# A change to a kernel

A Trainium2 kernel in raw Bass. Each change is traced through the code before it is run; then its result is given, and at the end why.

## The inputs

From the reference program:

~~~python
D_MODEL = 1024
BATCH = 1
SEQ = 256
DEPTH = 2
EPS = 1e-6
HEAD_DIM = 64
ATT_HEADS = 4
ATT_WIDTH = ATT_HEADS * HEAD_DIM
DILATED_PATTERNS = ((128, 1), (512, 4), (2048, 16))
ATT_BLOCK = 128
REL_BUCKETS = 32
REL_MAX_DISTANCE = 2048
GLA_HEADS = 4
GLA_DK = 64
GLA_DV = 128
GLA_RANK = 16
GLA_TAU = 16.0
GLA_CHUNK = 64
CONV_CH = 256
CONV_WIDTH = 3
MIX_WIDTH = ATT_WIDTH + GLA_HEADS * GLA_DV + CONV_CH
SPLIT_SIZES = (ATT_WIDTH, ATT_WIDTH, ATT_WIDTH,
               GLA_HEADS * GLA_DK, GLA_HEADS * GLA_DK,
               GLA_HEADS * GLA_DV, GLA_HEADS * GLA_DV,
               GLA_RANK,
               CONV_CH, CONV_CH, CONV_CH)
IN_COLS = 3 * ATT_WIDTH + 2 * GLA_HEADS * GLA_DK + 2 * GLA_HEADS * GLA_DV + GLA_RANK + 3 * CONV_CH
FFN_DENSE = 2816
N_EXPERTS = 8
TOP_K = 2
FFN_EXPERT = 3584
N_DENSE = (DEPTH + 1) // 2
N_MOE = DEPTH // 2
kernel_name = "hybrid_dilated_gla_shortconv_moe"
_drawn_inputs = setup_inputs
def setup_inputs(seed: int = 0) -> dict:
    key = jax.random.key(seed)
    ks = jax.random.split(key, 20)
    f32 = jnp.float32
    def nrm(k, shape, fan_in):
        return jax.random.normal(k, shape, f32) * fan_in ** -0.5
    def gain(k, shape):
        return 1.0 + 0.02 * jax.random.normal(k, shape, f32)
    return {
        "x": jax.random.normal(ks[0], (BATCH, SEQ, D_MODEL), f32),
        "w_mix_in": nrm(ks[1], (DEPTH, D_MODEL, IN_COLS), D_MODEL),
        "w_mix_out": nrm(ks[2], (DEPTH, MIX_WIDTH, D_MODEL), MIX_WIDTH),
        "g_mix": gain(ks[3], (DEPTH, D_MODEL)),
        "rel_bias": 0.2 * jax.random.normal(ks[4], (REL_BUCKETS, ATT_HEADS), f32),
        "gla_w_gate": nrm(ks[5], (DEPTH, GLA_RANK, GLA_HEADS * GLA_DK), GLA_RANK),
        "gla_b_gate": 0.1 * jax.random.normal(ks[6], (DEPTH, GLA_HEADS * GLA_DK), f32),
        "gla_g_norm": gain(ks[7], (DEPTH, GLA_DV)),
        "conv_w": nrm(ks[8], (DEPTH, CONV_WIDTH, CONV_CH), CONV_WIDTH),
        "g_ffn": gain(ks[9], (DEPTH, D_MODEL)),
        "ffn_w1": nrm(ks[10], (N_DENSE, D_MODEL, FFN_DENSE), D_MODEL),
        "ffn_w3": nrm(ks[11], (N_DENSE, D_MODEL, FFN_DENSE), D_MODEL),
        "ffn_w2": nrm(ks[12], (N_DENSE, FFN_DENSE, D_MODEL), FFN_DENSE),
        "moe_router": nrm(ks[13], (N_MOE, D_MODEL, N_EXPERTS), D_MODEL),
        "moe_w1": nrm(ks[14], (N_MOE, N_EXPERTS, D_MODEL, FFN_EXPERT), D_MODEL),
        "moe_w3": nrm(ks[15], (N_MOE, N_EXPERTS, D_MODEL, FFN_EXPERT), D_MODEL),
        "moe_w2": nrm(ks[16], (N_MOE, N_EXPERTS, FFN_EXPERT, D_MODEL), FFN_EXPERT),
        "g_final": gain(ks[17], (D_MODEL,)),
    }
def setup_inputs(seed=0):
    import zlib
    import numpy as np
    out = dict(_drawn_inputs(seed))
    spreads = {}
    factors = {}
    for name, (base, spread) in spreads.items():
        noise = np.random.default_rng([zlib.crc32(name.encode()), seed]).standard_normal(out[name].shape)
        drawn = base * np.exp(spread * noise) if base else spread * noise
        out[name] = __import__('jax').numpy.asarray(drawn.astype(out[name].dtype))
    for name, factor in factors.items():
        out[name] = (out[name] * factor).astype(out[name].dtype)
    return out
~~~

## The kernel

This version passes the check below. Parts that the changes do not touch are left out, as marked.

~~~python
from contextlib import ExitStack
import numpy as np
import concourse.bass as bass
from concourse import mybir
F32 = mybir.dt.float32
F32R = mybir.dt.float32r
I32 = mybir.dt.int32
U8 = mybir.dt.uint8
ALU = mybir.AluOpType
ACT = mybir.ActivationFunctionType
AX = mybir.AxisListType.X
ds = bass.ds
P = 128
D = 1024
SEQ = 256
NT = SEQ // P
KD = D // P
EPS = 1e-6
DEPTH = 2
HD = 64
NH = 4
DV = 128
RANK = 16
CONV = 256
EXPERTS = 8
F_DENSE = 2816
F_EXPERT = 3584
FC = 512
BLOCK = 2048
LEVELS = 7
GROUPS = 3
CAP = 32 * GROUPS
LIGHT = GROUPS - 1
LIGHT_PLACES = (1, EXPERTS - 1)
# ... lines 35 to 41 stand in the diff
DILATED_PATTERNS = ((128, 1), (512, 4), (2048, 16))
REL_BUCKETS = 32
REL_MAX_DISTANCE = 2048
C_AQ, C_AK, C_AV = 0, 256, 512
C_GQ, C_GK, C_GV, C_GR = 768, 1024, 1280, 1792
C_LR, C_IN, C_B, C_C = 2304, 2320, 2576, 2832
MIX_IN = [(C_AV, 256, 0, 8),
          (C_GR, 512, 0, 4), (C_GR, 512, 4, 4),
          (C_LR, 272, 0, 4), (C_LR, 272, 4, 4),
          (C_AQ, 512, 0, 4), (C_AQ, 512, 4, 4),
          (C_GV, 512, 0, 4), (C_GV, 512, 4, 4),
          (C_GQ, 512, 0, 4), (C_GQ, 512, 4, 4),
          (C_B, 512, 0, 4), (C_B, 512, 4, 4)]
OUT_ROWS = [0, 768, 256, 512]
N_IN = len(MIX_IN)
N_MIX = N_IN + len(OUT_ROWS)
DENSE_FULL = F_DENSE // FC
HALF = F_DENSE - DENSE_FULL * FC
N_DENSE_BLOCKS = 6 * DENSE_FULL + 3
BASE = [0, N_MIX + N_DENSE_BLOCKS]
DENSE0 = N_MIX
MOE0 = BASE[1] + N_MIX
SLOTS = 6
RAW_FIXED = 3
K_ID, K_IOTA, K_DOWN = 0, P, 2 * P
K_SLOT = K_DOWN + 16
K_LEV = K_SLOT + GROUPS + 1
K_COLS = K_LEV + 9 * P
def block_size(n):
    m = n - BASE[1] if n >= BASE[1] else n
    if m < N_IN:
        return MIX_IN[m][1] * MIX_IN[m][3]
    return BLOCK
def raw_plan():
    slot, use, before, count, last = {}, {}, {}, [0] * SLOTS, [None] * SLOTS
    for n in range(MOE0):
        m = n - BASE[1] if n >= BASE[1] else n
        s = (m + 1) % RAW_FIXED if m < N_MIX else (m - N_MIX) % SLOTS
        slot[n], before[n] = s, last[s]
        count[s] += 1
        use[n], last[s] = count[s], n
    return slot, use, before
def shape_constants():
    c = np.zeros((P, K_COLS), np.float32)
    c[:, K_ID:K_ID + P] = np.eye(P)
    s, t = np.meshgrid(np.arange(P), np.arange(P), indexing="ij")
    masks = np.zeros((P, LEVELS * P), np.int32)
    for level in range(LEVELS):
        half = 1 << level
        mid = t // (2 * half) * (2 * half) + half
        between = np.where(t >= mid, (s >= mid) & (s <= t), (s > t) & (s < mid))
        c[:, K_LEV + level * P:K_LEV + (level + 1) * P] = between
        masks[:, level * P:(level + 1) * P] = (s // (2 * half) == t // (2 * half)) & (s < mid) & (t >= mid)
    c[:, K_LEV + 7 * P:K_LEV + 8 * P] = s > t
    c[:, K_LEV + 8 * P:K_LEV + 9 * P] = s <= t
    c[:, K_IOTA:K_IOTA + P] = np.arange(P)
    c[:, K_DOWN:K_DOWN + 16] = np.tile(np.arange(EXPERTS, 0, -1), 2)
    c[:, K_SLOT:K_SLOT + GROUPS] = 32 * np.arange(GROUPS) + (np.arange(P) % 32)[:, None]
    onehot = np.zeros((REL_BUCKETS + 1, 512), np.float32)
    dist = 255 - np.arange(512)
    exact = REL_BUCKETS // 2
    d = np.maximum(dist, 0)
    ratio = np.log(np.maximum(d, 1).astype(np.float32) / exact) / np.float32(np.log(REL_MAX_DISTANCE / exact))
    large = np.minimum(exact + (ratio * (REL_BUCKETS - exact)).astype(np.int32), REL_BUCKETS - 1)
    onehot[np.where(d < exact, d, large), np.arange(512)] = 1.0
    held = sum(((dist >= 0) & (dist % dil == 0) & (dist // dil <= win // dil)).astype(np.int32)
               for win, dil in DILATED_PATTERNS)
    onehot[REL_BUCKETS] = np.where(held > 0, np.log(np.maximum(held, 1)), FAR)
    return c, masks, onehot
def trunk(nc, x_in, w_mix_in, w_mix_out, g_mix, rel_bias, gla_w_gate, gla_b_gate, gla_g_norm, conv_w,
          g_ffn, ffn_w1, ffn_w3, ffn_w2, moe_router, moe_w1, moe_w3, moe_w2, g_final, moe_w1_end, moe_w3_end,
          consts_in, masks_in, onehot_in, out):
    raw_slot, raw_use, raw_before = raw_plan()
    ctx = ExitStack()
    with ctx:
        at = [(nc.sbuf_base + 31) // 32 * 32]
        def place(name, cols, dt=F32, offset=None):
            size = 1 if dt == U8 else 4
            where = at[0] if offset is None else offset
            t = nc.alloc_sbuf_tensor_at(name, [P, cols], dt, offset=where)
            if offset is None:
                at[0] += (cols * size + 31) // 32 * 32
            return t
        raw_at = at[0]
        raw = [place(f"raw{i}", BLOCK) for i in range(RAW_FIXED)]
        w_at = [at[0], at[0] + SLOTS * 4 * BLOCK]
        whi = [place(f"whi{i}", BLOCK, F32R) for i in range(SLOTS)]
        wlo = [place(f"wlo{i}", BLOCK, F32R) for i in range(SLOTS)]
        x = place("x", NT * D)
        h_at = at[0]
        h = place("h", NT * D)
        f_at = at[0]
        f_hi = place("f_hi", KD * SEQ, F32R)
        f_lo = place("f_lo", KD * SEQ, F32R)
# ... lines 136 to 141 stand in the diff
        router = place("router", 16 * KD, F32R)
        arena = at[0]
        gv = place("gv", NT * NH * DV, offset=h_at)
        gr = place("gr", NT * NH * DV, offset=h_at + 4096)
        g_row_at = at[0]
        g_row = place("g_row", D)
        ffn_arena = at[0]
        qT = place("qT", 512)
        kT = place("kT", 512)
        pt_tail = place("pt_tail", 512)
        av = place("av", 512)
        bias0 = place("bias0", NH * P)
        bias1 = place("bias1", NH * 2 * P)
        qk_tail = place("qk_tail", 512)
        prob0 = place("prob0", NH * P)
        prob1 = place("prob1", NH * 2 * P)
        gqT = place("gqT", 512)
        gkT = place("gkT", 512)
        log_lo = place("log_lo", 512, F32R)
        decay = place("decay", 512)
        scores = place("scores", 1024)
        cross_at = at[0]
        cross = place("cross", 512)
        cin = place("cin", 512)
        cy = place("cy", 512)
        glr = place("glr", 256)
        w_gate = place("w_gate", 512)
        mix_end = at[0]
        base = {t: o for t, o in (("qT", ffn_arena), ("bias0", ffn_arena + 4 * 2048))}
        pT = place("pT", 1536, offset=base["qT"])
        mixed = [place(f"mixed{i}", 512, offset=base["bias0"] + 2048 * i) for i in range(3)]
        decays = [decay, place("decay_b", 512, offset=base["bias0"] + 2048 * 3)]
        log_hi = place("log_hi", 512, F32R, offset=cross_at)
        setup_sums = place("setup_sums", 9 * P, offset=base["qT"])
        go = place("go", 1024, offset=base["bias0"] + 4 * 2048)
        z_a = place("z_a", 512, offset=base["bias0"] + 4 * 2048 + 3 * 2048 + 4 * 2048)
        z_b = place("z_b", 512, offset=base["bias0"] + 4 * 2048 + 3 * 2048 + 5 * 2048)
        log_a = place("log_a", 512, offset=base["bias0"] + 4 * 2048 + 3 * 2048 + 5 * 2048)
        setup_hot = place("setup_hot", 512, offset=base["bias0"] + 4 * 2048)
        setup_rel = place("setup_rel", 8, offset=base["bias0"] + 5 * 2048)
        setup_bias = place("setup_bias", 512, offset=base["bias0"] + 4 * 2048 + 3 * 2048)
        warm = place("warm", 512, F32R, offset=base["bias0"] + 9 * 2048)
        setup_masks = place("setup_masks", LEVELS * P, I32, offset=base["bias0"] + 4 * 2048 + 3 * 2048 + 4 * 2048)
        setup_router = place("setup_router", 64, offset=base["bias0"] + 5 * 2048 + 256)
        at[0] = ffn_arena
        raw += [place(f"raw{i}", BLOCK) for i in range(RAW_FIXED, SLOTS)]
        gate_out = [place(f"gate_out{i}", FC) for i in range(2)]
        gT_at = at[0]
        gT_hi = [place(f"gT_hi{i}", FC, F32R) for i in range(2)]
        gT_lo = [place(f"gT_lo{i}", FC, F32R) for i in range(2)]
# ... lines 192 to 207 stand in the diff
        ring_at += [ffn_arena + 8192 * i for i in range(RING - 15)]
        ring = [place(f"ring{i}", BLOCK, offset=ring_at[i]) for i in range(RING)]
        assert max(mix_end, dense_end, moe_end) <= nc.sbuf_usable_end, (mix_end, dense_end, moe_end)
        xn_hi = place("xn_hi", NT * D, F32R, offset=f_at)
        xn_lo = place("xn_lo", NT * D, F32R, offset=f_at + 4 * NT * D)
        sq, ms, rs = small[:, 0:2], small[:, 2:4], small[:, 4:6]
        sq8, ms8, rs8 = small[:, 8:16], small[:, 16:24], small[:, 24:32]
        top, neg, rsum, rinv = small[:, 32:40], small[:, 40:48], small[:, 48:56], small[:, 56:64]
        power = small[:, 64:72]
        conv_k = small[:, 72:84]
        gnorm = small[:, 84:86]
        logit = small[:, 88:104]
        hot1, hot2, key, second = small[:, 104:120], small[:, 120:136], small[:, 136:152], small[:, 152:168]
        m1, m2, r1, r2 = small[:, 168:170], small[:, 170:172], small[:, 172:174], small[:, 174:176]
        gdiff, gexp, g1, g2 = small[:, 176:178], small[:, 178:180], small[:, 180:182], small[:, 182:184]
        chosen = nc.alloc_sbuf_tensor_at("chosen", [P, 16], F32R, offset=router_at + 256)
        router_parts = router[:].rearrange("p (k i e) -> p k i e", k=KD, i=2)
        router_whole = setup_router[:].rearrange("p (k e) -> p k e", k=KD)
        small2 = nc.alloc_sbuf_tensor_at("small2", [P, 64], F32, offset=max(mix_end, dense_end, moe_end))
        assert max(mix_end, dense_end, moe_end) + 64 * 4 + 512 + 64 + 32 <= nc.sbuf_usable_end
        gates, place1, most = small2[:, 0:16], small2[:, 16:32], small2[:, 48:49]
        most_int = nc.alloc_sbuf_tensor_at("most_int", [P, 8], I32, offset=max(mix_end, dense_end, moe_end) + 256)
        order = nc.alloc_sbuf_tensor_at("order", [P, 8], I32, offset=max(mix_end, dense_end, moe_end) + 256 + 32)
        versus = nc.alloc_sbuf_tensor_at("versus", [P, 64], F32, offset=router_at)[:, 0:49]
        counts, load, rank = small[:, 8:16], small[:, 16:24], small[:, 24:32]
        limit = small[:, 32:40]
        ones = nc.alloc_sbuf_tensor_at("ones", [P, P], F32, offset=max(mix_end, dense_end, moe_end) + 320)
        psum = ctx.enter_context(nc.psum_tensor("psum", [P, 8 * 512], F32))
        bank = [psum[:, 512 * i:512 * (i + 1)] for i in range(8)]
        bias_dram = nc.dram_tensor("bias_by_distance", [P, NH * 512], F32).ap()
        bias_once = nc.dram_tensor("bias_once", [NH, 512], F32).ap()
        def sem(name):
            return ctx.enter_context(nc.semaphore(name))
        raw_full = [sem(f"raw_full{i}") for i in range(SLOTS)]
        hi_ready, lo_ready, block_used = sem("hi_ready"), sem("lo_ready"), sem("block_used")
        raw_first, hi_first, lo_first = sem("raw_first"), sem("hi_first"), sem("lo_first")
        bias_spread, out_half = sem("bias_spread"), sem("out_half")
        warm_set, g_ps = sem("warm_set"), sem("g_ps")
        x_loaded = [sem(f"x_loaded{t}") for t in range(NT)]
        consts_loaded, tables_loaded, params_loaded = sem("consts_loaded"), sem("tables_loaded"), sem("params_loaded")
        hot_loaded, first_gains, gains_loaded = sem("hot_loaded"), sem("first_gains"), sem("gains_loaded")
        gate_loaded = sem("gate_loaded")
        bias_ps, bias_sb, bias_stored, bias_loaded = (sem(n) for n in ("bias_ps", "bias_sb", "bias_stored", "bias_loaded"))
        ones_set, power_set, router_split = sem("ones_set"), sem("power_set"), sem("router_split")
        masks_set, c_ps, c_sb, sums_set = sem("masks_set"), sem("c_ps"), sem("c_sb"), sem("sums_set")
        x_ready, squares, means, roots, h_ready = (sem(n) for n in ("x_ready", "squares", "means", "roots", "h_ready"))
        hT_ps, hT_hi, hT_ready = sem("hT_ps"), sem("hT_hi"), sem("hT_ready")
        q_ps, glr_ps, gq_ps, z_ps = (sem(n) for n in ("q_ps", "glr_ps", "gq_ps", "z_ps"))
        qk_sb, glr_sb, cin_sb, gqk_sb, av_sb, ln_sb = (sem(n) for n in ("qk_sb", "glr_sb", "cin_sb", "gqk_sb", "av_sb", "ln_sb"))
        log_ready, log_cast, log_split = sem("log_ready"), sem("log_cast"), sem("log_split")
        e_ps, decay_sb, level_sb, s_ps, s_sb = (sem(n) for n in ("e_ps", "decay_sb", "level_sb", "s_ps", "s_sb"))
        att_ps, logits_sb, top_sb, exp_sb, prob_ready = (sem(n) for n in ("att_ps", "logits_sb", "top_sb", "exp_sb", "prob_ready"))
        pT_ps, pT_sb, atto_ps = sem("pT_ps"), sem("pT_sb"), sem("atto_ps")
        gv_ps, gv_sb, gr_ps, gr_sb, gr_silu = (sem(n) for n in ("gv_ps", "gv_sb", "gr_ps", "gr_sb", "gr_silu"))
        conv_sb, o_ps, sq8_sb, ms8_sb, rs8_sb, go_sb, go_ps, out_ps = (
            sem(n) for n in ("conv_sb", "o_ps", "sq8_sb", "ms8_sb", "rs8_sb", "go_sb", "go_ps", "out_ps"))
        mix_hi, mix_ready = sem("mix_hi"), sem("mix_ready")
        h1_ps, h3_ps, silu_sb, g_ready, gT_ps, gT_h, gT_ready, y_ps = (
            sem(n) for n in ("h1_ps", "h3_ps", "silu_sb", "g_ready", "gT_ps", "gT_h", "gT_ready", "y_ps"))
        logit_ps, gdiff_sb, gexp_sb, chosen_sb, place_ps, place_sb, count_sb, xn_h, xn_ready = (
            sem(n) for n in ("logit_ps", "gdiff_sb", "gexp_sb", "chosen_sb", "place_ps", "place_sb", "count_sb", "xn_h", "xn_ready"))
        moe_full = [sem(f"moe_full{i}") for i in range(RING)]
        moe_used, e_silu, e_g, e_gT = (sem(n) for n in ("moe_used", "e_silu", "e_g", "e_gT"))
        pick_sb, xe_ps, xe_act, xe_dve, pickT_sb = (
            sem(n) for n in ("pick_sb", "xe_ps", "xe_act", "xe_dve", "pickT_sb"))
        diag_sb, rows_ps = sem("diag_sb"), sem("rows_ps")
        counts_ps, counts_sb = sem("counts_ps"), sem("counts_sb")
        down_end, last_back = sem("down_end"), sem("last_back")
        y_sb, y_split, back_ps, added = (sem(n) for n in ("y_sb", "y_split", "back_ps", "added"))
        rel_set = sem("rel_set")
        act_step, dve_step = sem("act_step"), sem("dve_step")
        stored = sem("stored")
        def ident():
            return consts[:, K_ID:K_ID + P]
        def halves(tile_, i):
            return tile_.rearrange("p (n two h) -> p n two h", two=2, h=1 << i)
        def level_banks(n):
            o = 512 * (4, 2)[n % 2]
            return psum[:, o:o + 1024]
        def quarter(f, j, t):
            return f[:, 4 * j * SEQ:4 * (j + 1) * SEQ].rearrange("p (k s) -> p k s", k=4)[:, :, t * P:(t + 1) * P]
# ... lines 289 to 291 left out
        def blocks_done(sweep, p, turn=0):
            return PER_EXPERT * turn + (RING + PER_SWEEP * sweep + 2 * 4 + p + 1)
        def y_count(sweep, e, turn=0):
            return turn + ((EXPERTS + 1) * sweep + e)
        def groups(sweep, p):
            return LIGHT if p in LIGHT_PLACES and sweep == 0 else GROUPS
# ... lines 298 to 309 left out
        def ring_slot(f):
            return f % RING
        def fills(f):
            return f // RING + 1
        def places_at(p):
            return 4 if p % 2 == 0 and p < EXPERTS - 2 else 2
        def rows_at(p):
            return xe[1 if p and p % 2 == 0 else 0]
        def gathering(sweep, p):
            return (EXPERTS // 2 + 1) * sweep + (p + 2) // 2
        def two_rows(first, n, i):
            two = psum[:, 512 * first:512 * (first + n)].rearrange("p (b c) -> p b c", b=n)[:, :, 0:4 * CAP]
            return two.rearrange("p b (k c) -> p b k c", k=2)[:, :, :, CAP * i:CAP * (i + 1)]
# ... lines 323 to 329 left out
        def _(sp):
# ... lines 331 to 341 left out
            def mixer(l):
                b = BASE[l]
                w = ktiles(w_mix_in[l])
                for i, (c, nc_, k, nk) in enumerate(MIX_IN):
# ... lines 346 to 356 left out
                for i, r in enumerate(OUT_ROWS):
                    fill(b + N_IN + i, ktiles(wo[r:r + 2 * P, :]), 2, D)
            def dense_chunk(c, turn):
                n = DENSE0 + 6 * c
                cols = ds(turn * FC + c * FC, FC)
                for i, w in enumerate((ffn_w1, ffn_w3)):
# ... lines 363 to 366 left out
                for k in range(2):
                    rows = ffn_w2[0][ds(turn * FC + (c * FC + 2 * P * k), 2 * P), :]
                    fill(n + 4 + k, ktiles(rows), 2, D, turn, 6)
            def free_slot(f, turn):
                slot = ring_slot(f)
                if f < RING and slot < RAW_FIXED:
# ... lines 373 to 375 left out
                elif f < RING:
                    sp.wait_ge(go_ps, 4)
                return ring[slot], f + 1
            def load_up(f, who, turn, j, some=None):
                nk = 1 if j < STEPS - 1 else 2
                for b in some or range(KD // nk):
                    to, until = free_slot(f + b, turn)
                    for i, (w, end) in enumerate(((moe_w1, moe_w1_end), (moe_w3, moe_w3_end))):
# ... lines 384 to 390 left out
            def load_down(f, who, turn, j):
                w = moe_w2[0].rearrange("e (n p k) d -> n p e k d", p=P, k=2)
                for b in range(QUARTER[j] // 64):
                    to, until = free_slot(f + b, turn)
                    for k in range(2):
                        src = w[4 * j + b, :, ds(who, 1), k, :].rearrange("p e d -> p (e d)")
                        sp.dma_start(to[:, D * k:D * (k + 1)], src
# ... lines 398 to 424 left out
            for t in range(NT):
                sp.dma_start(x[:, t * D:(t + 1) * D], x_in[0, t * P:(t + 1) * P, :]).then_inc(x_loaded[t], 16)
# ... lines 427 to 434 left out
            for i, w in enumerate((ffn_w1, ffn_w3)):
                fill(n + i, ktiles(w[0])[:, :, DENSE_FULL * FC:], KD, HALF)
            fill(n + 2, ktiles(ffn_w2[0][DENSE_FULL * FC:, :]), 2, D)
# ... lines 438 to 440 left out
            count = sp.value_load(most_int[0:1, 0:1], min_val=0, max_val=SEQ)
            with sp.If(count > CAP):
# ... lines 443 to 445 left out
            for t in range(NT):
                sp.wait_ge(h_ready, 8 + t + 1)
                sp.dma_start(out[0, t * P:(t + 1) * P, :], h[:, t * D:(t + 1) * D]).then_inc(stored, 16)
            sp.wait_ge(stored, 16 * NT)
        @block.gpsimd
        def _(pool):
            def gains(row):
                pool.dma_start(g_row[:], bass.AP(tensor=row.tensor, offset=row.offset, ap=[[0, P], [1, D]])
# ... lines 454 to 458 left out
            def bias_tiles(l):
                for i, (tile_, n) in enumerate(((bias0, P), (bias1, 2 * P))):
                    src = bass.AP(tensor=bias_dram.tensor, offset=255 - P * i, ap=[[NH * 512 - 1, P], [512, NH], [1, n]])
# ... lines 462 to 474 left out
            pool.dma_start(setup_router[:].rearrange("p (k e) -> p k e", k=KD),
# ... lines 476 to 481 left out
            pool.dma_start(bias_dram, bass.AP(tensor=bias_once.tensor, offset=bias_once.offset, ap=[[0, P], [1, NH * 512]])
# ... lines 483 to 509 left out
            count = pool.value_load(most_int[0:1, 0:1], min_val=0, max_val=SEQ)
            with pool.If(count > CAP):
# ... lines 512 to 515 left out
        def _(act):
# ... lines 517 to 524 left out
            def norm_squares(i, t):
                act.wait_ge(x_ready, 2 * (i - 1) + t + 1) if i else act.wait_ge(x_loaded[t], 16)
                nc.scalar.activation(h[:, t * D:(t + 1) * D], x[:, t * D:(t + 1) * D], ACT.Square,
                                     accum_out=sq[:, t:t + 1]).then_inc(squares, 1)
                act.wait_ge(squares, 2 * i + t + 1)
                nc.scalar.activation(ms[:, t:t + 1], sq[:, t:t + 1], ACT.Copy, scale=1.0 / D, bias=EPS).then_inc(means, 1)
# ... lines 531 to 677 left out
            def gathered(sweep, p):
                v = gathering(sweep, p)
                act.wait_ge(xe_ps, 2 * v + 1)
                if p in (-1, EXPERTS - 2):
                    nc.scalar.copy(xe[0][:, 0:4 * CAP], bank[3 if p < 0 else 0][:, 0:4 * CAP]).then_inc(xe_act, 1)
                    return
                for i in range(2):
                    to = xe[i][:, 0:4 * CAP].rearrange("p (b k c) -> p b k c", b=2, k=2)
                    ins = nc.scalar.copy(to, two_rows(0, 2, i))
                ins.then_inc(xe_act, 1)
            def expert(sweep, e, turn=0, last=False):
                for j, p in enumerate((-1, 7, 19, 27)):
                    silu(sweep, j, p, e, turn, groups(sweep, e))
                if last:
                    n = groups(sweep, e) - 1
                    act.wait_ge(down_end, sweep + 1)
                    nc.scalar.copy(y_hi[:, 0:256 * n], bank[6][:, 0:256 * n]).then_inc(y_sb, 1)
                    act.wait_ge(moe_used, blocks_done(sweep, PER_EXPERT * e + 33))
                    nc.scalar.copy(y_hi[:, 256 * n:256 * (n + 1)], bank[7][:, 0:256]).then_inc(y_sb, 1)
# ... lines 697 to 701 left out
                nc.scalar.copy(rows_of(y_hi, n), down_rows(n)).then_inc(y_sb, 1)
# ... lines 703 to 732 left out
            for t in range(NT):
                nc.scalar.copy(xn_hi[:, t * D:(t + 1) * D], h[:, t * D:(t + 1) * D]).then_inc(xn_h, 1)
# ... lines 735 to 740 left out
            count = act.value_load(most_int[0:1, 0:1], min_val=0, max_val=SEQ)
            with act.If(count > CAP):
# ... lines 743 to 747 left out
        def _(dve):
# ... lines 749 to 762 left out
            def norm_row(i, t):
                dve.wait_ge(roots, 2 * i + t + 1)
                if i == 0:
                    dve.wait_ge(g_ps, 1)
                    nc.vector.scalar_tensor_tensor(h[:, t * D:(t + 1) * D], psum[:, 6 * 512:8 * 512], rs[:, t:t + 1],
                                                   x[:, t * D:(t + 1) * D], ALU.mult, ALU.mult).then_inc(h_ready, 1)
                    return
                dve.wait_ge(gains_loaded, 16 * i)
                nc.vector.scalar_tensor_tensor(h[:, t * D:(t + 1) * D], x[:, t * D:(t + 1) * D], rs[:, t:t + 1],
# ... lines 772 to 781 left out
            def mixer(l):
# ... lines 783 to 911 left out
                for t in range(NT):
                    for j in range(2):
# ... lines 914 to 917 left out
                        o = D * t + 512 * j
# ... lines 919 to 934 left out
            def dense_chunk(c, turn=0):
# ... lines 936 to 947 left out
                else:
# ... lines 949 to 952 left out
                    for t in range(NT):
                        dve.wait_ge(y_ps, c + 1) if t == 0 else dve.wait_ge(block_used, BASE[1])
                        for j in range(2):
                            o = D * t + 512 * j
# ... lines 957 to 969 left out
            def pick_rows(*experts):
                for i, who in enumerate(experts):
                    for t in range(NT):
                        a = CAP * (2 * t + i)
                        ins = nc.vector.tensor_scalar(pick[:, a:a + CAP], consts[:, K_IOTA:K_IOTA + CAP],
                                                      place1[:, ds(who + EXPERTS * t, 1)], None, ALU.is_equal)
                ins.then_inc(pick_sb, 1)
            def gathered(sweep, p):
                v = gathering(sweep, p)
                if p in (-1, EXPERTS - 2):
                    dve.wait_ge(xe_ps, 2 * v + 2)
                    nc.vector.tensor_copy(xe[0][:, 4 * CAP:8 * CAP], bank[4 if p < 0 else 1][:, 0:4 * CAP]
# ... lines 982 to 984 left out
                for i in range(2):
                    to = xe[i][:, 4 * CAP:8 * CAP].rearrange("p (b k c) -> p b k c", b=2, k=2)
                    ins = nc.vector.tensor_copy(to, two_rows(2, 2, i))
                ins.then_inc(xe_dve, 1)
            def route():
# ... lines 990 to 1019 left out
                for t in range(NT):
                    rest(xn_lo[:, D * t:D * (t + 1)], h[:, D * t:D * (t + 1)], xn_hi[:, D * t:D * (t + 1)], xn_h, t + 1,
# ... lines 1022 to 1024 left out
                nc.vector.tensor_copy(ones_r[:], ones[:])
# ... lines 1026 to 1040 left out
            def order_experts():
# ... lines 1042 to 1062 left out
                link(nc.vector.tensor_scalar(limit, rank, float(n - 2), -32.0 * (GROUPS - LIGHT), ALU.is_ge, ALU.mult))
                link(nc.vector.tensor_scalar(limit, limit, float(CAP), None, ALU.add))
                link(nc.vector.tensor_tensor(load, counts, limit, ALU.subtract))
                link(nc.vector.tensor_reduce(most, load, AX, ALU.max))
                nc.vector.tensor_scalar(most_int[:, 0:1], most, float(CAP), None, ALU.add).then_inc(count_sb, 1)
            def mult(sweep, j, e, turn):
# ... lines 1069 to 1073 left out
                for o, n in ((0, rows_ * q),) if j < STEPS - 1 else tuple((256 * g, q) for g in range(rows_)):
                    a = o * q // 256
                    ins = nc.vector.transpose(gT[j % 2][:, a:a + n].rearrange("p (b k s) -> p b k s", k=2, s=32),
                                              gate[j % 2][:, o:o + n].rearrange("p (b c k) -> p b k c", c=32, k=2))
                ins.then_inc(e_gT, 1)
            def spread_places(who):
                for t in range(NT):
                    ins = nc.vector.tensor_scalar(diag[:, P * t:P * (t + 1)], ident(),
                                                  place1[:, ds(who + EXPERTS * t, 1)], None, ALU.mult)
                ins.then_inc(diag_sb, 1)
            def picks_turned(sweep, e, v):
                dve.wait_ge(rows_ps, v + 1)
                for g in range(groups(sweep, e)):
                    ins = nc.vector.tensor_scalar(pickT[:, SEQ * g:SEQ * (g + 1)], bank[places_at(e)][:, 0:SEQ],
# ... lines 1088 to 1091 left out
            def expert(sweep, e, turn=0, last=False):
# ... lines 1093 to 1107 left out
                if last:
                    n = 256 * (groups(sweep, e) - 1)
                    rest(y_lo[:, 0:n], bank[6][:, 0:n], y_hi[:, 0:n], y_sb, y_count(sweep, e) + 1, y_split)
                    rest(y_lo[:, n:n + 256], bank[7][:, 0:256], y_hi[:, n:n + 256], y_sb, y_count(sweep, e) + 2, y_split)
                else:
                    n = groups(sweep, e)
                    rest(rows_of(y_lo, n), down_rows(n), rows_of(y_hi, n), y_sb, y_count(sweep, e, turn) + 1, y_split)
                if not last:
                    dve.wait_ge(back_ps, turn + ((EXPERTS - 1) * sweep + e + 1))
                for t in range(NT):
# ... lines 1118 to 1122 left out
                    old = x[:, t * D:(t + 1) * D].rearrange("p (q c) -> p q c", q=4)
# ... lines 1124 to 1131 left out
            def sweep_experts(sweep):
                if sweep:
                    for t in range(NT):
                        to = place1[:, EXPERTS * t:EXPERTS * (t + 1)]
                        link(nc.vector.tensor_tensor(to, to, limit, ALU.subtract) if sweep == 1 else
                             nc.vector.tensor_scalar(to, to, -float(CAP), None, ALU.add))
# ... lines 1138 to 1149 left out
            nc.vector.memset(small2[:, 56:57], 0.0).then_inc(moe_used, RING)
# ... lines 1151 to 1187 left out
            count = dve.value_load(most_int[0:1, 0:1], min_val=0, max_val=SEQ)
            with dve.If(count > CAP):
# ... lines 1190 to 1197 left out
        def _(pe):
# ... lines 1199 to 1206 left out
            def rows(k, t):
                o = k * SEQ + t * P
                return f_hi[:, o:o + P], f_lo[:, o:o + P]
            def feats(k):
                return f_hi[:, k * SEQ:(k + 1) * SEQ], f_lo[:, k * SEQ:(k + 1) * SEQ]
            def turn_rows(i, t):
                pe.wait_ge(h_ready, 2 * i + t + 1)
                for k in range(KD):
                    ins = pe.transpose(bank[2 * t + k // 4][:, k % 4 * P:(k % 4 + 1) * P],
                                       h[:, t * D + k * P:t * D + (k + 1) * P], ident())
                    if k % 4 == 3:
                        ins.then_inc(hT_ps, 1)
            def by_feature(blocks, cols, outs, free=True):
                ks = [(n, k) for n, nk in blocks for k in range(nk)]
                for i, (bk, at_, c, signal) in enumerate(outs):
                    for j, (n, k) in enumerate(ks):
# ... lines 1223 to 1226 left out
                        ins = split3(bank[bk][:, at_:at_ + SEQ], w_hi, w_lo, f_h, f_l, j == 0, j == len(ks) - 1)
# ... lines 1228 to 1245 left out
            def by_token(blocks, cols, t, bk, at_, signal):
                ks = [(n, k) for n, nk in blocks for k in range(nk)]
                for j, (n, k) in enumerate(ks):
# ... lines 1249 to 1273 left out
            def first_values():
                def part(t, ks, f, w, first=False, last=False):
                    for k in ks:
                        ins = mm(bank[5][:, 256 * t:256 * (t + 1)], f[:, k * SEQ + t * P:k * SEQ + (t + 1) * P],
                                 w[:, 256 * k:256 * (k + 1)], start=first and k == 0, stop=last and k == KD - 1,
# ... lines 1279 to 1292 left out
                for t in range(NT):
                    pe.wait_ge(hT_hi, 2 * t + 2)
                    part(t, range(4, KD), f_hi, whi[0])
                    part(t, range(4, KD), f_hi, wlo[0])
                for t in range(NT):
                    pe.wait_ge(hT_ready, 2 * t + 2)
                    ins = part(t, range(KD), f_lo, whi[0], last=True)
# ... lines 1300 to 1302 left out
            def mixer(l):
# ... lines 1304 to 1313 left out
                by_feature([(b + 3, 4), (b + 4, 4)], 272,
                           [(2, 0, 0, glr_ps), (3, 0, RANK, None), (3, SEQ, RANK + P, None)])
                by_feature([(b + 5, 4), (b + 6, 4)], 512,
                           [(0, 0, 0, None), (0, SEQ, P, q_ps), (1, 0, 2 * P, None), (1, SEQ, 3 * P, None)])
# ... lines 1318 to 1327 left out
                for t in range(NT):
                    n = P * (t + 1)
                    for i in range(NH):
                        off, pr = head(i)
                        bk = ((0, 3), (1, 2))[t][i % 2]
                        ins = mm(bank[bk][:, pr * n:(pr + 1) * n], qT[off:off + HD, pr * SEQ + t * P:pr * SEQ + (t + 1) * P],
                                 kT[off:off + HD, pr * SEQ:pr * SEQ + n], start=True, stop=True)
# ... lines 1335 to 1338 left out
                def decay_sums(pair):
                    if pair:
                        pe.wait_ge(decay_sb, 8 * l + 2 * pair)
                    for pr in range(2):
                        for t in range(NT):
                            o = bank[6 + pr][:, t * SEQ:(t + 1) * SEQ].rearrange("p (two t) -> p two t", two=2)
# ... lines 1345 to 1351 left out
                by_feature(qk_gates, 512, [(4, 0, 0, None), (4, SEQ, P, gq_ps)], free=False)
# ... lines 1353 to 1356 left out
                by_feature(qk_gates, 512, [(5, 0, 2 * P, None), (5, SEQ, 3 * P, None)])
# ... lines 1358 to 1365 left out
                def level(n):
# ... lines 1367 to 1378 left out
                    for pr in range(2):
                        for t in range(NT if i < LEVELS else 1):
                            for odd in range(2):
# ... lines 1382 to 1384 left out
                                o = pr * SEQ
# ... lines 1386 to 1389 left out
                def conv_part(out_, half):
                    n = b + 11 + half
                    pe.wait_ge(lo_ready, n + 1)
                    bk, at_ = 1, SEQ * (out_ % 2)
                    c = (2 * P, 3 * P, 0, P)[out_]
                    for k in range(4):
                        w_hi, w_lo = weights(n, k, 512, c, c + P)
                        f_h, f_l = feats(4 * half + k)
                        ins = split3(bank[bk][:, at_:at_ + SEQ], w_hi, w_lo, f_h, f_l, half == 0 and k == 0,
# ... lines 1399 to 1403 left out
                def project(j, t, ks=(0, 1)):
# ... lines 1405 to 1407 left out
                    for k in ks:
                        for half in range(2):
                            w_hi, w_lo = weights(n, k, D, 512 * half, 512 * (half + 1))
# ... lines 1411 to 1419 left out
                def attend():
                    pe.wait_ge(pT_sb, 3 * l + 3)
                    for i in range(NH):
# ... lines 1423 to 1425 left out
                        o = bank[0][off:off + HD, pr * SEQ:(pr + 1) * SEQ]
                        mm(o[:, 0:P], values(0), pT[:, i * P:(i + 1) * P], start=True, stop=True)
                        mm(o[:, P:SEQ], values(0), pT[:, 512 + i * P:512 + (i + 1) * P], start=True, stop=False)
                        ins = mm(o[:, P:SEQ], values(1), pT[:, 1024 + i * P:1024 + (i + 1) * P], start=False, stop=True)
# ... lines 1430 to 1508 left out
            def down(y0, g_h, g_l, blocks, first, final, ready, v, signal):
                pe.wait_ge(ready, v)
                k0 = 0
                for i, (w, v_) in enumerate(blocks):
                    pe.wait_ge(lo_ready, v_)
                    for k in range(2):
                        for half in range(2):
                            o = k * D + 512 * half
# ... lines 1517 to 1569 left out
            def gather(v, first):
                def part(k, xn, t, start, stop):
                    a = t * D + k * P
                    return mm(bank[first + k // 4][:, k % 4 * CAP:(k % 4 + 1) * CAP], xn[:, a:a + P],
                              pick[:, 2 * CAP * t:2 * CAP * t + CAP], start=start, stop=stop, skip_group_check=True)
                pe.wait_ge(pick_sb, v + 1)
                for k in range(KD):
                    for t in range(NT):
                        part(k, xn_hi, t, k % 4 == 0 and t == 0, False)
                for t in range(NT):
                    pe.wait_ge(xn_ready, t + 1)
                    for k in range(KD):
# ... lines 1582 to 1584 left out
            def gather_two(v, done):
                pe.wait_ge(pick_sb, v + 1)
                for k in range(KD):
# ... lines 1588 to 1591 left out
                    for t in range(NT):
                        for xn in (xn_hi, xn_lo):
                            a = t * D + k * P
                            ins = mm(bank[k // 2][:, 2 * CAP * (k % 2):2 * CAP * (k % 2 + 1)], xn[:, a:a + P],
                                     pick[:, 2 * CAP * t:2 * CAP * (t + 1)], start=t == 0 and xn is xn_hi,
                                     stop=t == NT - 1 and xn is xn_lo)
                ins.then_inc(xe_ps, 1)
            def turn_places(v, bk):
                pe.wait_ge(diag_sb, v + 1)
                mm(bank[bk][:, 0:SEQ], ones_r[:], diag[:], start=True, stop=True).then_inc(rows_ps, 1)
            def arrived(f, turn):
                pe.wait_ge(moe_full[ring_slot(f)], 32 * fills(f))
            def e_up(j, f, turn, rows_, some, n=GROUPS):
                q = QUARTER[j]
                nk = 1 if j < STEPS - 1 else 2
                for b in some:
                    w = ring[ring_slot(f + b)][:].rearrange("p (i k c) -> p k i c", k=nk, i=2)
                    arrived(f + b, turn)
                    for kk in range(nk):
                        k = nk * b + kk
                        for g in range(n):
                            for t in range(4):
                                o = 32 * t
                                ins = mm(banks(j, n)[o:o + 32, g, 0:2 * q].rearrange("p (i b c) -> p i b c", i=2, c=64),
                                         rows_[:, k * CAP + 32 * g:k * CAP + 32 * (g + 1)],
                                         w[:, kk, :, :].rearrange("p i (b t c) -> p i b t c", t=4, c=64)[:, :, :, t, :],
                                         start=k == 0, stop=k == KD - 1)
                    ins.then_inc(moe_used, 1)
            def e_down(sweep, j, f, e, turn, count):
# ... lines 1621 to 1623 left out
                for n in range(tiles):
# ... lines 1625 to 1627 left out
                    for g in range(count):
                        a = q_ * g + 32 * n
                        bk, at_ = down_place(g, count)
                        for q in range(4):
                            o = 1024 * (n % 2) + 256 * q
                            ins = mm(bank[bk][32 * q:32 * (q + 1), at_:at_ + 256],
                                     gT[j % 2][:, a:a + 32], w[:, o:o + 256], start=j == 0 and n == 0 and at_ == 0,
# ... lines 1635 to 1637 left out
            def last_down(sweep, f, e):
# ... lines 1639 to 1642 left out
                def group(b, g):
                    bk, at_ = down_place(g, count)
                    w = ring[ring_slot(f + b)]
                    for k in range(2):
                        a = QUARTER[j] * g + 32 * (2 * b + k)
                        for q in range(4):
                            o = 1024 * k + 256 * q
                            ins = mm(bank[bk][32 * q:32 * (q + 1), at_:at_ + 256],
                                     gT[j % 2][:, a:a + 32], w[:, o:o + 256], start=False, stop=b == blocks - 1 and k == 1,
# ... lines 1652 to 1660 left out
            def back(t, g, first, at_, n=GROUPS):
                for part in (y_hi, y_lo):
                    for q in range(4):
                        a = SEQ * g + t * P
                        ins = mm(bank[first + q][:, at_:at_ + 256], pickT[32 * q:32 * (q + 1), a:a + P],
                                 part[32 * q:32 * (q + 1), 256 * g:256 * (g + 1)], start=g == 0 and part is y_hi,
                                 stop=g == n - 1 and part is y_lo)
# ... lines 1668 to 1740 left out
            for t in range(NT):
# ... lines 1742 to 1745 left out
                for k in range(KD):
# ... lines 1747 to 1750 left out
                for k in range(KD):
                    if k % 4 == 0:
                        pe.wait_ge(hT_ready, 12 + 2 * t + k // 4 + 1)
                    ins = mm(o[:, 0:8], rows(k, t)[1], router[:, 16 * k:16 * k + 8], start=False, stop=k == KD - 1)
# ... lines 1755 to 1769 left out
            count = pe.value_load(most_int[0:1, 0:1], min_val=0, max_val=SEQ)
            with pe.If(count > CAP):
                for sweep in range(1, SWEEPS):
                    sweep_experts(sweep)
_OUT_SHAPE = (1, SEQ, D)
def kernel(x, w_mix_in, w_mix_out, g_mix, rel_bias, gla_w_gate, gla_b_gate, gla_g_norm, conv_w, g_ffn,
# ... lines 1776 to 1783 left out
    given.update(conv_w=taps, gla_g_norm=np.asarray(gla_g_norm).T)
    for name in ("moe_w1", "moe_w3"):
        end = np.asarray(given[name])[0, :, :, 4 * sum(QUARTER[:-1]):]
        given[name + "_end"] = end.reshape(EXPERTS, KD // 2, 2, P, -1).transpose(0, 1, 3, 2, 4).reshape(
            EXPERTS, KD // 2, P, -1)
    c, m, o = shape_constants()
    given.update(shape_consts=c, shape_masks=m, shape_buckets=o)
# ... lines 1791 to 1800 left out
~~~

## The check

Each version is built for the chip and then run in the instruction-level simulator with its race detector on. The run must end, and the outputs must be finite and agree with the reference within bounds. A version can fail by a data race, a semaphore race, a deadlock, NaN or inf, wrong values, a read of memory that it has not written, or a refusal by the build. The simulator fills memory that was never written with NaN and refuses most reads of bytes that still belong to an earlier tile.

## Change 1, to the kernel above

~~~diff
--- before.py
+++ after.py
@@ -35,7 +35,7 @@
 SWEEPS = -(-(SEQ - 32 * LIGHT) // CAP) + 1
 QUARTER = [256, 256, 256, 128]
 STEPS = len(QUARTER)
-RING = 18
+RING = 19
 PER_EXPERT = 42
 PER_SWEEP = PER_EXPERT * EXPERTS
 FAR = -1.0e30
@@ -136,6 +136,7 @@
         consts = place("consts", K_COLS - 9 * P)
         sums_at = at[0]
         sums = place("sums", 9 * P, F32R)
+        masks_at = at[0]
         masks = place("masks", LEVELS * P, U8)
         small = place("small", 224)
         router_at = at[0]
@@ -192,16 +193,18 @@
         dense_end = at[0]
         at[0] = ffn_arena
         at[0] += (RING - 15) * 4 * BLOCK
-        xe = [place("xe0", KD * CAP), place("xe1", KD * CAP, offset=g_row_at)]
+        xe = [place("xe0", KD * CAP, offset=sums_at + 4 * 2 * NT * CAP), place("xe1", KD * CAP, offset=g_row_at)]
+        gate_at = at[0]
         gate = [place(f"gate{i}", GROUPS * 256) for i in range(2)]
-        gT = [place(f"gT{i}", GROUPS * 256, offset=o) for i, o in enumerate((at[0], h_at))]
+        gT_at = at[0]
+        gT = [place(f"gT{i}", GROUPS * 256, offset=o) for i, o in enumerate((gT_at, h_at))]
         at[0] += 4 * GROUPS * 256
-        y_hi = place("y_hi", GROUPS * 256, F32R)
-        y_lo = place("y_lo", GROUPS * 256, F32R, offset=h_at + 4 * D)
-        pickT = place("pickT", GROUPS * SEQ, F32R)
-        diag = place("diag", SEQ, F32R)
+        y_hi = place("y_hi", GROUPS * 256, F32R, offset=gate_at + 4 * GROUPS * 256)
+        y_lo = place("y_lo", GROUPS * 256, F32R, offset=gT_at)
+        pickT = place("pickT", GROUPS * SEQ, F32R, offset=h_at + 4 * D)
+        diag = place("diag", SEQ, F32R, offset=h_at + 4 * D + 4 * GROUPS * SEQ)
         pick = place("pick", 2 * NT * CAP, F32R, offset=sums_at)
-        ones_r = place("ones_r", P, F32R, offset=sums_at + 4 * 2 * NT * CAP)
+        ones_r = place("ones_r", P, F32R, offset=masks_at)
         moe_end = at[0]
         ring_at = [raw_at, raw_at + 8192, raw_at + 2 * 8192]
         ring_at += [w_at[i % 2] + 8192 * (1 + i // 2) for i in range(10)] + w_at
~~~

### Trace

1. The diff, in order.
 - `RING = 18` becomes 19. This touches `moe_full`, `ring`, `ring_slot`, `fills`, `blocks_done` and the `moe_used` preload.
 - `masks_at` records where `masks` starts.
 - `xe0` moves to `sums_at + 1536`.
 - `gate_at` is new, and `gT_at` is assigned again.
 - `y_hi` moves onto `gate[1]`, and `y_lo` onto `gT[0]`.
 - `pickT` and `diag` move into the second half of `h`.
 - `ones_r` moves to `masks_at`.

2. Ring arithmetic. `ring_at` has 3 + 10 + 2 = 15 entries plus `RING - 15` = 4, so 19. The new slot 18 is `ffn_arena` + 24576..32768. Fill f=18 goes to slot 18 on fill 1, f=19 to slot 0 on fill 2, and f=37 to slot 18 on fill 2. `arrived` waits 32 * `fills(f)` on the slot's own semaphore. The value `f + 1` equals RING + (f - RING + 1), the preload plus consumption of block f - 19. `memset(...).then_inc(moe_used, RING)` scales with it, and so does `blocks_done`. The numbers agree.

3. Does slot 18 land on live data? Slots 15 to 17 cover dense `raw3..5`. Slot 18 covers `gate_out` and `gT_hi` in the dense layout, and `gkT` (24576), `log_lo` (26624), `decay` (28672), `scores` (30720 on) and `z_a` (30720) in the mixer layout. `free_slot` has `elif f < RING: sp.wait_ge(go_ps, 4)`. That wait already guards slot 17, which holds `go` at 16384..20480, so it stands for all layer 1 transposes of `go`. The dense block belongs to layer 0 and is over. `gkT`, `log_lo`, `decay` and `scores` feed the `o` product that `go` is made from, so their reads lie upstream. `cross`, `cin`, `cy` and `w_gate` begin at 34816 or later. Part of `free_slot` is left out, but the printed branch covers the new fill.

4. Space. After the ring, `gate_at` = 32768, the two gates end at 38912, and `gT[0]` ends at 41984, which is `moe_end`. `mix_end` is 44032, so the maximum does not grow and `small2`, `ones` and the rest stay put. No line before the reassignment uses the dense `gT_at`. One more semaphore brings the total to roughly 140, under the 256 on the core (the Trainium skill's page "Trainium Architecture — The Big Picture"), of which some are reserved.

5. Sizes of the aliases. `sums` is 1152 * 4 = 4608 bytes. `pick` takes 0..1536 and `xe0` takes 1536..4608 (768 * 4 = 3072), exactly to the end. `ones_r` needs 512 bytes and `masks` has 896. In `h` (8192 bytes), `gT[1]` takes 0..3072, `pickT` 4096..7168 and `diag` 7168..8192, exactly to the end. No two overlap.

6. Are `sums` and `masks` dead when overwritten? `xe0` is written after `xe_ps`, from a gather that needs routing, which needs the layer 1 mixer output. `sums` serves the mixer's decay sums, and after the mixer `keep_warm` and the routing's place products on TensorE, all issued before that gather. `masks` serves the mixer's levels; `ones_r` is written on VectorE in `route()`. Both overwrites come later, by the data chain and TensorE's order.

7. Can `diag` overwrite `h` before the split into `xn_hi` and `xn_lo` has read it? `pick_rows` may run before the split, since `gather` starts its high part on `pick_sb` and waits `xn_ready` only afterwards. Could `spread_places` run that early too? `turn_places` itself waits only `pe.wait_ge(diag_sb, v + 1)` before it reads `ones_r`. In the passing version the copy into `ones_r` therefore likely precedes the first `diag_sb` increment on VectorE. That copy stands after the `rest(xn_lo...)` loop, whose calls wait `xn_h` at t + 1, so ScalarE's reads of `h` are over. VectorE's own reads precede, and the `link` waits that follow them in `route()` cover them. `pickT` comes after `rows_ps`, later still. This closes.

8. The end of `h`'s MoE life. `norm_squares` writes half t of `h` after `x_ready`. The half t=1 now holds `pickT` and `diag`. `x_ready` for t=1 follows the addition of the second `back`, the last reader of `pickT`; `diag` was read earlier. Half t=0 holds `gT[1]` as before.

9. `y_lo` on `gT[0]`. Within an expert, steps 0 and 2 use `gT[0]`, steps 1 and 3 use `gT[1]`. `y_lo` is written after `y_sb`, which follows the whole down product; the step 2 down reads come before step 3 on TensorE, which completes matmuls in program order. In the other direction, the next expert's step 0 transpose writes `gT[0]`. `expert` on VectorE does `rest(rows_of(y_lo...))` and then `dve.wait_ge(back_ps, ...)` for the same e, so the next expert's write follows `back`.

10. `y_lo` for the last expert. ScalarE copies after `down_end` while the last group of `last_down` may still run. That group reads `gT[j % 2]`; if j is the final step 3, this is `gT[1]` in `h`, not the bytes being written. The line setting j is left out, but `start=False` and the final `stop` fit step 3.

11. `y_hi` on `gate[1]`: forward direction. Step 3's transposes read `gate[1]` and signal `e_gT`. The down product of step 3 needs their result, and ScalarE copies to `y_hi` only after that product, or after `down_end` for the last expert. The increment hangs on the last transpose of the step, so all three groups are read.

12. `y_hi`: backward direction. ScalarE writes the next expert's step 1 SiLU into `gate[1]`. Does that follow the PE reads of `y_hi` in `back`? Block counts per expert are up0 8, up1 16, down0 20, up2 28, down1 32, up3 36, down2 40, and for the last expert down3 42, matching p = -1, 7, 19, 27, 33. Step 1 SiLU thus waits until the next expert's up1 has completed. If `back(e)` is issued before up1 it is finished by then; if after, there is a race.

13. Which one? The issue order is left out. By banks: VectorE multiplies the next step 0 only after adding `back(e)`, as far as the printed order shows, so up0's result (3 banks with three groups) is live through `back`. `back` writes `first + q`, four banks. An up1 issued ahead of it would hold three more: 3 + 4 + 3 = 10, above 8. So `back(e)` must precede up1 for the full-group experts. The same bodies serve the light ones. TensorE order then makes the `moe_used` wait cover the reads, and VectorE's read of `y_hi` precedes `y_split`, hence `back`.

14. Weighing. Sizes fit to the byte and every count scales with RING. The riskiest new access is ScalarE's step 1 SiLU write over `y_hi`, closed by the `moe_used` wait together with the bank count; the left-out issue order keeps some doubt. Next is `diag` over `h`, closed by the `diag_sb` and `ones_r` order. The forecast is a pass.

Verdict before the run: it passes the check (chance of passing: 82 in 100).

### Result

The version passed the check. It also gave the right result on a Trainium2 chip.

## Why change 1 passed

A near version failed with a data race:

~~~text
RaceCondition: Single-core race (core 0)
WRITE(h_65) without proper synchronization with prior op READ(pickT_129) which is PE instruction #8316, but this WRITE is only synchronized with PE instructions through #8311.
Prior Instruction I-19787 :  PE Matmult out=[dt.float32@psum_set+2048:[[4096, 128], [1, 256]]] in=[dt.float32r@y_lo_128_set:[[768, 32], [1, 256]], dt.float32r@pickT_129_set+128:[[768, 32], [1, 128]]] start_tensor_calc=False stop_tensor_calc=False tile_size=(32, 128) tile_position=(0, 0) 
[cut]
~~~

From that version to this one:

~~~diff
--- before.py
+++ after.py
@@ -202,6 +202,6 @@
         y_hi = place("y_hi", GROUPS * 256, F32R, offset=gate_at + 4 * GROUPS * 256)
         y_lo = place("y_lo", GROUPS * 256, F32R, offset=gT_at)
-        pickT = place("pickT", GROUPS * SEQ, F32R, offset=h_at + 4 * GROUPS * 256)
-        diag = place("diag", SEQ, F32R, offset=h_at + 2 * 4 * GROUPS * 256)
+        pickT = place("pickT", GROUPS * SEQ, F32R, offset=h_at + 4 * D)
+        diag = place("diag", SEQ, F32R, offset=h_at + 4 * D + 4 * GROUPS * SEQ)
         pick = place("pick", 2 * NT * CAP, F32R, offset=sums_at)
         ones_r = place("ones_r", P, F32R, offset=masks_at)
~~~

`h` is 8192 bytes per partition, and `norm_squares(i, t)` rewrites it one 4096-byte half at a time. For t=0 it waits only for that half's `x_ready`, while `back` for t=1 may still be running. Bytes that `back` for t=1 reads must therefore stay out of the first half.

Here `pickT` starts at `h_at + 4 * D`, covering bytes 4096..7168, and `diag` covers 7168..8192. Both end exactly inside the second half. That half is rewritten only after the second `x_ready`, which follows the addition of the second `back`. The first half holds only `gT[1]` (0..3072), whose last reads, in the last expert's down product, come before that expert's `back`.

The near version put `pickT` at 3072..6144, so 3072..4096 lay in the first half. The blamed read `pickT_129_set+128` with 128 columns is g=0, t=1, bytes 3584..4096 of `h`. The write to `h_65` was ordered only through PE #8311, and the read is #8316. The writer is likely ScalarE's `Square` for t=0. The message names `h_65` but not the writing instruction.

The rule comes from the code and the message: a scratch alias must lie in the half whose rewrite waits for its last reader.

The trace in hindsight. The forecast was right. Step 8 decided it: "The half t=1 now holds `pickT` and `diag`", and `x_ready` for t=1 follows the last reader. It did not weigh the straddling placement, and step 14 ranked the `y_hi` alias as riskier. Steps 3, 7, 10, 12 and 13 lean on left-out lines: the `go_ps` count, the place of the first `spread_places`, the value of j in `last_down`, and the TensorE issue order. In step 13 the bank count covers three groups only; with two groups 2 + 4 + 2 = 8 banks would fit, so the light experts rested on "The same bodies". The pass shows no race reported in the simulated run for these aliases; the overflow sweeps are not known to have run.

To carry over. When scratch tiles are moved into a buffer that is later rewritten in parts, compute the byte range of each tile against each part, and check that the part's rewrite waits for that tile's last reader.
